# A change to a kernel

A Trainium2 kernel in Tile. Each change is traced through the code before it is run; then its result is given, and at the end why.

## The inputs

From the reference program:

~~~python
D_MODEL = 2048
BATCH = 1
SEQ = 512
DEPTH = 1
MIX_WIDTH = D_MODEL
ATTN_WIDTH = MIX_WIDTH // 2
LRU_WIDTH = MIX_WIDTH - ATTN_WIDTH
HEAD_DIM = 64
N_Q_HEADS = ATTN_WIDTH // HEAD_DIM
N_KV_HEADS = 4
Q_PER_KV = N_Q_HEADS // N_KV_HEADS
WINDOW = 128
BLOCK = 128
ROPE_THETA = 10000.0
LRU_BLOCK = 64
N_LRU_BLOCKS = LRU_WIDTH // LRU_BLOCK
CONV_WIDTH = 4
CONV_PAD_LEFT = 2
CONV_PAD_RIGHT = CONV_WIDTH - 1 - CONV_PAD_LEFT
LRU_C = 8.0
PEER_HEADS = 8
PEER_QDIM = 256
PEER_HALF = PEER_QDIM // 2
N_KEYS = 128
N_EXPERTS = N_KEYS * N_KEYS
PEER_TOPK = 16
PEER_CHUNK = 128
EPS = 1e-6
NEG = -1e30
Q_COLS = N_Q_HEADS * HEAD_DIM
KV_COLS = N_KV_HEADS * HEAD_DIM
IN_COLS = Q_COLS + 2 * KV_COLS + 2 * LRU_WIDTH
kernel_name = "hymba_swa_rglru_peer_encoder"
~~~

## The kernel

This version passes the check below. Parts that the changes do not touch are left out, as marked.

~~~python
from contextlib import ExitStack
import numpy as np
import concourse.bass as bass
import concourse.tile as tile
from concourse import mybir
from concourse._compat import with_exitstack
F32 = mybir.dt.float32
F32R = mybir.dt.float32r
I32 = mybir.dt.int32
U32 = mybir.dt.uint32
AF = mybir.ActivationFunctionType
ALU = mybir.AluOpType
AX = mybir.AxisListType
PSUM = bass.MemoryType.PSUM
DRAM = bass.MemoryType.DRAM
S = 512
D = 2048
KD = D // 128
NT = S // 128
EPS = 1e-6
NEG = -1e30
NQ = 16
NKV = 4
HD = 64
NH = 8
TOPK = 16
NSLOT = NH * TOPK
NBLK = 128
GRP = 4
# ... lines 30 to 38 stand in the diff
LEAD = 1
NB = 4
G_AHEAD = 3
N_TRANS = 6
G_STEPS = [(tt, t) for tt in range(1, NT) for t in range(NB1 if tt == 1 else 0, 128, NB)]
C_GMIX = 0
C_CW = 16
C_CB = 48
C_BA = 56
C_BX = 72
C_LAM = 88
C_GA = 104
# ... lines 51 to 68 stand in the diff
            tasks += [("lists", 3)]
        tasks += [("g", n)]
    hooks, ticks_on, since = [], False, 0.0
    pe, dve, act = 0.0, 4.0, 0.0
    while tasks:
        if len(hooks) % 4 == 0:
            dve, act = dve + 2.35, act + 2.4
# ... lines 76 to 82 stand in the diff
            t = tasks.pop(0)
            if t[0] == "g":
                cost, arg = ((1.37, 2.2, 1.22), (2.06, 0.6, 1.22))[t[1] % 2], t[1]
            elif t[0] == "pre":
                cost, arg = (1.8, 0.6, 0.0), t[1]
            elif t[0] == "lists":
                cost, arg = (0.0, 0.5, 0.9), t[1]
            elif t[0] in ("soft_a", "soft_b"):
                cost, arg = (t[2], 0.5, 0.0), t[1]
            else:
                cost, arg = t[1:], None
# ... lines 94 to 103 stand in the diff
    nbg = -(-len(hooks) // 4)
    hooks += [[] for _ in range(4 * nbg - len(hooks))]
    lead0 = nbg + N_TRANS
    done, runs, order = lead0, [], [("u", b) for b in range(lead0)]
    order += [("w", b) for b in range(PR + LEAD)]
    for g in range(NP - 1):
        b0 = (g + 1) * PR
        r = NBLK - done if g == NP - 2 else min(max(3, b0 + PR + LEAD - done), NBLK - done)
        todo, run = list(range(b0 + LEAD, b0 + PR)), []
        if g:
            order.append(("w", b0))
        for i in range(r):
            ready = [b for b in todo if b < done + i]
# ... lines 117 to 125 left out
    for kind, b in order:
        if kind == "u":
            seen.append(b)
        elif b < seen[-1] - 1:
            spilled.add(b)
# ... lines 131 to 156 left out
):
    nc = tc.nc
    V, A, P, T = nc.vector, nc.scalar, nc.gpsimd, nc.tensor
    def pool(name, bufs=1, side="left", **kw):
        es = ExitStack()
        p = es.enter_context(tc.tile_pool(name=name, bufs=bufs, side=side, reuse_waits="tile", **kw))
        ctx.callback(es.close)
        return p, es.close
    ctx.enter_context(tc.manual_schedule())
    hooks, lead0, runs, spilled = stage_plan()
    const, _ = pool("const")
    rawp, _ = pool("raw", bufs=2)
    hip, _ = pool("hi", bufs=2)
    lop, _ = pool("lo", bufs=2)
    stat, _ = pool("stat", bufs=2)
    psA = ctx.enter_context(tc.tile_pool(name="psA", bufs=4, space=PSUM))
    psB = ctx.enter_context(tc.tile_pool(name="psB", bufs=2, space=PSUM))
    psC = ctx.enter_context(tc.tile_pool(name="psC", bufs=2, space=PSUM))
# ... lines 175 to 180 stand in the diff
    id_sb = const.tile([128, 128], F32, name="id_sb")
    io_sb = const.tile([128, 128], F32, name="io_sb")
    eps_sb = const.tile([128, 1], F32, name="eps_sb")
    cols_sb = const.tile([128, NCOL], F32, name="cols_sb")
    def col(c):
        return cols_sb[:, c:c + 1]
    srcs = []
    w1_order = [0, 2]
    for ct in range(2, 8):
        w1_order += [2 * ct - 3, 2 * ct]
    w1_order += [13, 15]
    for i in w1_order:
        srcs.append((w1[i], "p k c -> p (k c)"))
# ... lines 194 to 223 left out
    def load(i):
        if i >= len(srcs) or i in raws:
            return
        src, how = srcs[i]
        raw = rawp.tile([128, D], F32, tag="raw", name="raw")
        if how is None:
            nc.sync.dma_start(out=raw, in_=src)
        else:
            nc.sync.dma_start(out=raw, in_=src.rearrange(how))
        raws[i] = raw
    def split(i):
        load(i)
        raw = raws.pop(i)
        if i < N3 and i % 3 == 2:
            hi = st["xp"].tile([128, D], F32R, tag="hi", name="hi")
            lo = st["xp"].tile([128, D], F32R, tag="lo", name="lo")
        else:
            hi = hip.tile([128, D], F32R, tag="hi", name="hi")
            lo = lop.tile([128, D], F32R, tag="lo", name="lo")
# ... lines 243 to 249 left out
    def flush_lo():
        while pend_lo:
            e, lo, raw, hi = pend_lo.pop(0)
            for en, c in ((e, slice(0, D)),) if e else ((V, slice(0, D // 2)), (P, slice(D // 2, D))):
# ... lines 254 to 265 left out
    def mm3(ps, ah, al, bh, bl, first, last):
        T.matmul(ps, ah, bh, start=first, stop=False)
        T.matmul(ps, ah, bl, start=False, stop=False)
        T.matmul(ps, al, bh, start=False, stop=last)
    def rstd_of(ssq, n, w=1):
        r = stat.tile([128, w], F32, tag=f"rstd{w}", name="rstd")
        A.activation(out=r, in_=ssq, func=AF.Sqrt, scale=1.0 / n, bias=eps_sb)
        V.reciprocal(out=r, in_=r)
        return r
    xgp, xg_close = pool("xg")
    ytl, ytl_close = pool("ytl", side="right")
    hx, hx_close = pool("hx", side="right")
    st["xp"] = hx
    xsp, xs_close = pool("xs", bufs=4, side="right")
    xh = xgp.tile([128, KD, S], F32R, name="xh")
    xl = xgp.tile([128, KD, S], F32R, name="xl")
    ylh = ytl.tile([128, 8, S], F32R, name="ylh")
    yll = ytl.tile([128, 8, S], F32R, name="yll")
    rstd = const.tile([128, NT], F32, name="rstd")
    rstd8 = const.tile([128, NT], F32, name="rstd8")
# ... lines 286 to 292 stand in the diff
    load(0)
    for kk in range(4):
        nc.sync.dma_start(out=xraw[0][:, kk, :], in_=xt[0, :, kk, :])
    nc.sync.dma_start(out=xraw[1], in_=xt[1])
    load(1)
    for u in (2, 3):
        nc.sync.dma_start(out=xraw[u], in_=xt[u])
    P.dma_start(out=id_sb, in_=ident)
    P.dma_start(out=io_sb, in_=iota)
    ones = const.tile([128, 1], F32, name="ones")
    sp2 = const.tile([128, 16], F32, name="sp2")
    sp4 = const.tile([128, 16], F32, name="sp4")
    hb = const.tile([128, 32], F32, name="hb")
    nl = const.tile([128, 16], F32, name="nl")
    sg = const.tile([128, 16], F32, name="sg")
    t1 = const.tile([128, 16], F32, name="t1")
    t2 = const.tile([128, 16], F32, name="t2")
    lam = cols_sb[:, C_LAM:C_LAM + 16]
    P.memset(ones, 1.0)
    V.tensor_scalar(out=nl, in0=lam, scalar1=-1.0, scalar2=None, op0=ALU.mult)
    V.tensor_tensor(sg, lam, nl, op=ALU.min)
    A.activation(out=sg, in_=sg, func=AF.Sigmoid)
    V.tensor_scalar(out=hb, in0=cols_sb[:, C_BA:C_BA + 32], scalar1=0.5, scalar2=None, op0=ALU.mult)
    V.tensor_scalar(out=t1, in0=sg, scalar1=-1.0, scalar2=2.0, op0=ALU.mult, op1=ALU.add)
    V.reciprocal(out=t1, in_=t1)
    V.tensor_tensor(t1, t1, sg, op=ALU.mult)
    V.tensor_tensor(t2, t1, t1, op=ALU.mult)
    V.tensor_scalar(out=sp2, in0=t2, scalar1=1.0 / 17, scalar2=None, op0=ALU.mult)
    for n in (15, 13, 11, 9, 7, 5, 3):
        V.scalar_tensor_tensor(out=sp2, in0=sp2, scalar=1.0 / n, in1=t2, op0=ALU.add, op1=ALU.mult)
    V.scalar_tensor_tensor(out=sp2, in0=sp2, scalar=1.0, in1=t1, op0=ALU.add, op1=ALU.mult)
    V.tensor_scalar(out=nl, in0=nl, scalar1=0.0, scalar2=None, op0=ALU.max)
    V.scalar_tensor_tensor(out=sp2, in0=sp2, scalar=2.0, in1=nl, op0=ALU.mult, op1=ALU.add)
    V.tensor_scalar(out=sp2, in0=sp2, scalar1=2.0, scalar2=None, op0=ALU.mult)
    V.tensor_scalar(out=sp4, in0=sp2, scalar1=-2.0, scalar2=None, op0=ALU.mult)
# ... lines 328 to 338 left out
    xt_split(2)
    xt_split(3)
    ahead(3)
    ssq = stat.tile([128, NT], F32, name="ssq")
    for tt in range(NT):
        raw = xsp.tile([128, D], F32, tag="xs", name="xs")
        nc.sync.dma_start(out=raw, in_=x[tt * 128:(tt + 1) * 128, :])
        A.activation(out=raw, in_=raw, func=AF.Square, accum_out=ssq[:, tt:tt + 1])
    load(3)
    load(4)
    r4 = rstd_of(ssq, D, NT)
    V.tensor_copy(rstd, r4)
# ... lines 351 to 358 stand in the diff
    gwt = [lru1.tile([128, 4, 128], F32, name=f"gwt{i}") for i in range(2)]
    ysum = lru1.tile([128, S], F32, name="ysum")
    xrp = lru1.tile([128, S + 3], F32, name="xrp")
    P.memset(xrp, 0.0)
    for g in gwt:
        P.memset(g, 0.0)
    def load_gw(ct):
        t = gwt[ct % 2]
        P.dma_start(out=t[0:64, :, 0:64], in_=gw[ct, 0:64])
        P.dma_start(out=t[64:128, :, 64:128], in_=gw[ct, 64:128])
    load_gw(0)
    load_gw(1)
    rbs = []
    for tt in range(NT):
        rb = lru2.tile([128, 128], F32, tag="rb", name="rb", bufs=NT)
        V.tensor_scalar(out=rb, in0=id_sb, scalar1=0.0, scalar2=rstd[:, tt:tt + 1], op0=ALU.mult, op1=ALU.add)
        rbs.append(rb)
    def proj_cm(n=3):
        hi, lo = take(n)
        ps = psB.tile([128, S], F32, tag="B", name="ps_cm")
        for k in range(KD):
            c = slice(k * 128, (k + 1) * 128)
# ... lines 381 to 383 left out
    def lru_conv(ct, ps):
        V.tensor_tensor(xrp[:, 2:2 + S], ps, rbc, op=ALU.mult)
        cv = lru2.tile([128, S], F32, tag="cv", name="cv", bufs=2)
        V.tensor_scalar(out=cv, in0=xrp[:, 0:S], scalar1=col(C_CW + ct), scalar2=col(C_CB + ct),
                        op0=ALU.mult, op1=ALU.add)
        for j in range(1, 4):
            V.scalar_tensor_tensor(out=cv, in0=xrp[:, j:j + S], scalar=col(C_CW + 8 * j + ct),
                                   in1=cv, op0=ALU.mult, op1=ALU.add)
        cvs[ct] = cv
    def lru_gates(ct):
        gps = []
        for g in range(4):
            p = psA.tile([128, S], F32, tag="A", name=f"ps_gate{g}")
            T.matmul(p, gwt[ct % 2][:, g, :], cvs[ct], start=True, stop=True)
# ... lines 398 to 426 left out
    def add_ysq():
        while ysqs:
            V.tensor_tensor(ysum, ysum, ysqs.pop(), op=ALU.add)
    def lru_scan(ct):
        q = seqs.pop(ct)
        cv = cvs.pop(ct)
        for e, ti, s, w in q:
            V.scalar_tensor_tensor(out=s, in0=e, scalar=1.0, in1=s, op0=ALU.add, op1=ALU.mult)
        for e, ti, s, w in q:
            V.scalar_tensor_tensor(out=w, in0=e, scalar=1.0, in1=w, op0=ALU.add, op1=ALU.mult)
        for e, ti, s, w in q:
            V.scalar_tensor_tensor(out=ti, in0=ti, scalar=1.0, in1=cv, op0=ALU.add, op1=ALU.mult)
        for e, ti, s, w in q:
            V.tensor_scalar(out=s, in0=s, scalar1=-1.0, scalar2=1.0, op0=ALU.mult, op1=ALU.add)
        for e, ti, s, w in q:
            V.scalar_tensor_tensor(out=w, in0=w, scalar=0.5, in1=ti, op0=ALU.mult, op1=ALU.mult)
        for d, (e, ti, s, w) in enumerate(q):
            sl = (slice(None), slice(None, None, -1)) if d else (slice(None), slice(None))
            V.tensor_tensor_scan(out=e[sl], data0=s[sl], data1=w[sl], initial=0.0, op0=ALU.mult, op1=ALU.add)
        h = lru2.tile([128, S], F32, tag="h", name="h", bufs=2)
        V.tensor_tensor(h, q[0][0], q[1][0], op=ALU.add)
        hs[ct] = h
    def lru_gelu(ct):
        A.activation(out=gls[ct], in_=gls[ct], func=AF.Gelu_apprx_tanh)
    def lru_out(ct):
        y, gl = hs.pop(ct), gls.pop(ct)
        V.tensor_tensor(y, y, gl, op=ALU.mult)
# ... lines 454 to 459 left out
        A.activation(out=ylh[:, ct, :], in_=y, func=AF.Copy, scale=col(C_GB + ct))
        V.scalar_tensor_tensor(out=yll[:, ct, :], in0=y, scalar=col(C_GB + ct),
                               in1=ylh[:, ct, :].bitcast(F32), op0=ALU.mult, op1=ALU.subtract)
    def gate_in(ct, ps):
        gl = lru2.tile([128, S], F32, tag="gl", name="gl", bufs=2)
        V.tensor_tensor(gl, ps, rbc, op=ALU.mult)
        gls[ct] = gl
    w01 = [take(2), take(2)]
    ps_0, ps_1 = [psA.tile([128, S], F32, tag="A", name="ps_cm") for _ in range(2)]
    for i, u in ((0, 0), (0, 1), (1, 0), (1, 1), (0, 2), (1, 2), (0, 3), (1, 3)):
        for k in range(4 * u, 4 * u + 4):
            c = slice(k * 128, (k + 1) * 128)
            mm3((ps_0, ps_1)[i], w01[i][0][:, c], w01[i][1][:, c], xh[:, k, :], xl[:, k, :], k == 0, k == KD - 1)
    ps_g = proj_cm(2)
    ps_rb = psC.tile([128, S], F32, tag="C", name="ps_rb")
    for tt in range(NT):
        T.matmul(ps_rb[:, tt * 128:(tt + 1) * 128], rbs[tt], id_sb, start=True, stop=True)
# ... lines 477 to 504 left out
    def piece(c_units, lh, ll, outer=None, hook=None, banks="AAAA"):
        ps = [(psB if b == "B" else psA).tile([128, 512], F32, tag=b, name=f"ps_p{tt}") for tt, b in enumerate(banks)]
        nk = 4 * c_units
        for kq in range(c_units):
# ... lines 509 to 514 left out
            for n, (kk, tt) in enumerate(todo):
# ... lines 516 to 518 left out
                c = slice(kk * 512, (kk + 1) * 512)
# ... lines 520 to 530 left out
    ps_y = psC.tile([128, NT], F32, tag="C", name="ps_y")
    for tt in range(NT):
        T.matmul(ps_y[:, tt:tt + 1], ysum[:, tt * 128:(tt + 1) * 128], ones, start=True, stop=True)
# ... lines 534 to 551 left out
    P.dma_start(out=sink_sb, in_=sink.to_broadcast([128, NQ]))
    def do_rope(src, nh, tt, dst):
        def bc(i):
            return rope_sb[:, i, tt, :].unsqueeze(1).to_broadcast([128, nh, 32])
        s4 = src.rearrange("p (h two d) -> p h two d", two=2, d=32)
        x1, x2 = s4[:, :, 0, :], s4[:, :, 1, :]
        a = rop.tile([128, nh, 32], F32, tag="ra", name="ra")
        b = rop.tile([128, nh, 32], F32, tag="rb", name="rb")
        V.tensor_tensor(a, x1, bc(0), op=ALU.mult)
        P.tensor_tensor(b, x2, bc(1), op=ALU.mult)
# ... lines 562 to 564 left out
        V.tensor_tensor(a2, x2, bc(0), op=ALU.mult)
        P.tensor_tensor(b2, x1, bc(1), op=ALU.mult)
        V.tensor_tensor(dst[:, :, 32:64], a2, b2, op=ALU.add)
    def transposes(src, n, dst):
        pt = psC.tile([128, 512], F32, tag="C", name="pt")
        for j in range(n):
            T.transpose(pt[:, j * 128:(j + 1) * 128], src[:, j * 128:(j + 1) * 128], id_sb)
# ... lines 572 to 574 left out
        A.activation(out=s[:, 0:256], in_=ps[:, 0:256], func=AF.Copy, scale=rstd[:, tt:tt + 1])
        A.activation(out=vt[:, tt, :], in_=ps[:, 256:512], func=AF.Copy, scale=rstd[:, tt:tt + 1])
# ... lines 577 to 584 left out
        A.activation(out=s, in_=ps, func=AF.Copy, scale=rstd8[:, tt:tt + 1])
# ... lines 586 to 591 left out
    _, ps = next(gen)
# ... lines 593 to 596 left out
        for kq, ps in gen:
# ... lines 598 to 603 left out
    ps_l0 = [psA.tile([128, 512], F32, tag="A", name=f"ps_l{tt}") for tt in range(NT)]
    late.append(todo.pop(0)())
    hi, lo = take()
    for kk in range(4):
        cc = slice(kk * 512, (kk + 1) * 512)
        for tt in range(NT):
            d = slice(tt * 128, (tt + 1) * 128)
# ... lines 611 to 618 left out
    x20p, _ = pool("x20")
    x2p, x2_close = pool("x2")
# ... lines 621 to 623 left out
    x2 = [x20p.tile([128, D], F32, name="x2_0")]
    for tt in (3, 2, 1):
        x2.insert(1, x2p.tile([128, D], F32, name=f"x2_{tt}"))
    yah = yta.tile([128, 8, S], F32R, name="yah")
    yal = yta.tile([128, 8, S], F32R, name="yal")
    for tt in range(NT):
        P.dma_start(out=x2[tt], in_=x[tt * 128:(tt + 1) * 128, :])
# ... lines 631 to 633 left out
    def att_scores(n, pr):
# ... lines 635 to 637 left out
        for hh in range(2):
            ps = psB.tile([128, 512], F32, tag="B", name="ps_s")
            pl = slice(hh * 64, hh * 64 + 64)
            T.matmul(ps[:, 0:nk], qT[pl, pr, n * 128:(n + 1) * 128],
                     kT[pl, pr // 2, k0 * 128:k0 * 128 + nk], start=True, stop=True)
            mo = (k0 - n + 1) * 128
            V.tensor_tensor(s[:, hh, 0:nk], ps[:, 0:nk], mask_sb[:, mo:mo + nk], op=ALU.add)
        m = att.tile([128, 2], F32, tag="m", name="m_att", bufs=4)
        es = att.tile([128, 2], F32, tag="es", name="es", bufs=4)
        skv = sink_sb[:, 2 * pr:2 * pr + 2]
        V.tensor_reduce(out=m, in_=s[:, :, 0:nk], op=ALU.max, axis=AX.X)
        V.tensor_tensor(m, m, skv, op=ALU.max)
        V.tensor_tensor(es, skv, m, op=ALU.subtract)
        V.tensor_scalar(out=m, in0=m, scalar1=-1.0, scalar2=None, op0=ALU.mult)
        return dict(n=n, pr=pr, s=s, m=m, es=es, k0=k0, nk=nk)
# ... lines 653 to 655 left out
        A.activation(out=es, in_=es, func=AF.Exp)
# ... lines 657 to 660 left out
    def att_tr(f):
# ... lines 662 to 664 left out
        for hh in range(2):
            pt = psC.tile([128, 512], F32, tag="C", name="pt_att")
            for b in range(nb):
                T.transpose(pt[:, b * 128:(b + 1) * 128], s[:, hh, b * 128:(b + 1) * 128], id_sb)
# ... lines 669 to 671 left out
    def att_pv(f):
        n, pr, den, es, k0, nb = f["n"], f["pr"], f["den"], f["es"], f["k0"], f["nk"] // 128
        ps = psB.tile([128, 512], F32, tag="B", name="ps_o")
        kv = pr // 2
        for hh in range(2):
            for b in range(nb):
                T.matmul(ps[:, hh * 64:hh * 64 + 64], f["p"][hh][:, b * 128:(b + 1) * 128],
                         vt[:, k0 + b, kv * 64:kv * 64 + 64], start=(b == 0), stop=(b == nb - 1))
        V.tensor_tensor(den, den, es, op=ALU.add)
        V.reciprocal(out=den, in_=den)
        if pr == 0:
            y_cur[n] = att1.tile([128, 8, 2, HD], F32, tag="ya", name="y_att")
        V.tensor_tensor(y_cur[n][:, pr], ps[:, 0:128].rearrange("p (a b) -> p a b", a=2),
                        den.unsqueeze(2).to_broadcast([128, 2, HD]), op=ALU.mult)
# ... lines 686 to 691 left out
    def att_yt(n, y, q):
        pt = psC.tile([128, 512], F32, tag="C", name="pt_y")
        for j in range(4):
            T.transpose(pt[:, j * 128:(j + 1) * 128], y[:, (4 * q + j) * 128:(4 * q + j + 1) * 128], id_sb)
        yt = att1.tile([128, 4, 128], F32, tag="yt", name="yt")
        V.tensor_tensor(yt, pt.rearrange("p (j t) -> p j t", j=4),
                        cols_sb[:, C_GA + 4 * q:C_GA + 4 * q + 4].unsqueeze(2).to_broadcast([128, 4, 128]),
                        op=ALU.mult)
        d = (slice(None), slice(4 * q, 4 * q + 4), slice(n * 128, (n + 1) * 128))
        A.copy(yah[d], yt)
        V.tensor_tensor(yal[d], yt, yah[d].bitcast(F32), op=ALU.subtract)
    def att_gen():
        prev = []
        outs = []
        for n in range(NT):
            for pr in range(8):
                f = att_scores(n, pr)
# ... lines 709 to 714 left out
                if len(prev) > 3:
                    g = prev.pop(0)
                    att_pv(g)
                    if g["pr"] == 7:
# ... lines 719 to 736 left out
    def add_tile0(c, tt, p, r):
        d = x2[tt][:, c * 512:(c + 1) * 512]
        V.scalar_tensor_tensor(out=d, in0=p, scalar=r[:, tt:tt + 1], in1=d, op0=ALU.mult, op1=ALU.add)
    ag = att_gen()
    for c in range(4):
        ps = ps_l0 if c == 0 else [psA.tile([128, 512], F32, tag="A", name=f"ps_l{tt}") for tt in range(NT)]
        for kq in range(2):
# ... lines 744 to 746 left out
            for kk in range(4):
                k = 4 * kq + kk
                cc = slice(kk * 512, (kk + 1) * 512)
                for tt in range(NT):
                    d = slice(tt * 128, (tt + 1) * 128)
# ... lines 752 to 755 left out
    for _ in ag:
        pass
    V.tensor_reduce(out=ssqa, in_=ssqh, op=ALU.add, axis=AX.X)
# ... lines 759 to 764 left out
    xnp, _ = pool("xn", side="right")
    H1 = xnp.tile([128, KD, DW], F32R, name="H1")
    L1 = xnp.tile([128, KD, DW], F32R, name="L1")
    uap, _ = pool("ua", bufs=3, side="right")
    gbp, gb_close = pool("gb", side="right")
    gbc = gbp.tile([128, D], F32, name="gbc")
    P.dma_start(out=gbc, in_=g_ffn.to_broadcast([128, D]))
    sq4 = gbp.tile([128, NT, 4], F32, name="sq4")
    jk4 = gbp.tile([128, 512], F32, name="jk4")
    def sq_piece(c, tt):
        A.activation(out=jk4, in_=x2[tt][:, c * 512:(c + 1) * 512], func=AF.Square, accum_out=sq4[:, tt, c:c + 1])
    def add_tile(c, tt, p, r):
        d = x2[tt][:, c * 512:(c + 1) * 512]
        V.scalar_tensor_tensor(out=d, in0=p, scalar=r[:, tt:tt + 1], in1=d, op0=ALU.mult, op1=ALU.add)
        sq_piece(c, tt)
    def norm_tile(tt):
        xn = gbp.tile([128, D], F32, tag="xn", name="xn", bufs=3)
        sq = stat.tile([128, 1], F32, tag="sqx", name="sqx")
        V.tensor_reduce(out=sq, in_=sq4[:, tt, :], op=ALU.add, axis=AX.X)
        r = rstd_of(sq, D)
        if tt:
            A.dma_start(out=x2d[(tt - 1) * 128:tt * 128, :], in_=x2[tt])
        h0, h1 = slice(0, 1024), slice(1024, 2048)
        V.scalar_tensor_tensor(out=xn[:, h0], in0=x2[tt][:, h0], scalar=r, in1=gbc[:, h0],
                               op0=ALU.mult, op1=ALU.mult)
        A.activation(out=xn[:, h1], in_=x2[tt][:, h1], func=AF.Copy, scale=r)
        P.tensor_tensor(xn[:, h1], xn[:, h1], gbc[:, h1], op=ALU.mult)
        if tt == 0:
            P.dma_start(out=xnd[0:128, :], in_=xn)
        if tt == 1:
            P.dma_start(out=xnd[128:128 + NB1, :], in_=xn[0:NB1, :])
        return xn
    def xnt_tile(tt, xn, p0=psB, t0="B"):
        for q in range(4):
            pt = (p0, psC)[q % 2].tile([128, 512], F32, tag=(t0, "C")[q % 2], name="pt_x")
            for j in range(4):
                T.transpose(pt[:, j * 128:(j + 1) * 128], xn[:, (4 * q + j) * 128:(4 * q + j + 1) * 128], id_sb)
            if tt == 0:
                hd, ld = H0[:, 4 * q:4 * q + 4, :], L0[:, 4 * q:4 * q + 4, :]
            else:
                d = slice((tt - 1) * 128, tt * 128)
# ... lines 806 to 809 left out
    def mm_z(tt, w, kq):
        d = slice(tt * 128, (tt + 1) * 128)
        for kk in range(4):
            k, cc = 4 * kq + kk, slice(kk * 512, (kk + 1) * 512)
# ... lines 814 to 818 left out
        for kq, ps in piece(2, xsl(yah), xsl(yal)):
# ... lines 820 to 836 left out
    xnt_tile(1, xn1, psA, "A")
# ... lines 838 to 846 left out
    lst, _ = pool("lst")
    idx1 = lst.tile([128, NB1], I32, name="idx1")
    gate1 = lst.tile([128, NB1], F32, name="gate1")
# ... lines 850 to 853 left out
    ef = lst.tile([128, NSLOT], F32, name="ef")
    i1f = lst2.tile([128, NT, NSLOT], F32, name="i1f")
    i2f = lst2.tile([128, NT, NSLOT], F32, name="i2f")
    gts = lst2.tile([128, NT, NSLOT], F32, name="gts")
# ... lines 858 to 862 left out
    def xh_of(t0, t1):
        return lambda k, tt: t0[:, k, :] if tt == 0 else t1[:, k, (tt - 1) * 128:tt * 128]
# ... lines 865 to 867 left out
    xnp, _ = pool("xn0", side="right")
    gat, _ = pool("gat", bufs=3, side="right")
    rt1, rt1_close = pool("rt1")
    rt2, rt2_close = pool("rt2", bufs=2)
    sk_sb = rt1.tile([128, 16, 128], F32, name="sk_sb")
    P.dma_start(out=sk_sb, in_=sk)
    io16 = io_sb[:, 0:16].unsqueeze(1).to_broadcast([128, 32, 16])
    cand = rt1.tile([128, 2, 112], F32, name="cand")
    V.memset(cand, -3.0e38)
    def top16(srcs_):
        for src, val, ind in srcs_:
            V.max(out=val[:, 0:8], in_=src)
        for src, val, ind in srcs_:
            V.max_index(out=ind[:, 0:8], in_max=val[:, 0:8], in_values=src)
        for src, val, ind in srcs_:
            V.match_replace(out=src, in_to_replace=val[:, 0:8], in_values=src, imm_value=-3.0e38)
        for src, val, ind in srcs_:
            V.max(out=val[:, 8:16], in_=src)
        for src, val, ind in srcs_:
            V.max_index(out=ind[:, 8:16], in_max=val[:, 8:16], in_values=src)
# ... lines 888 to 890 left out
    def route_tr():
        if queue:
            c, tt, q = queue.pop(0)
            qt = rt1.tile([128, 4, 128], F32, tag="qt", name="qt")
            transposes(q, 4, qt)
            cur["sc"] = (c, tt, qt)
    def route_sc():
        if "sc" in cur:
            c, tt, qt = cur.pop("sc")
            ps = psS[0].tile([128, 512], F32, tag=psS[1], name="ps_sc")
            for j in range(4):
                T.matmul(ps[:, j * 128:(j + 1) * 128], qt[:, j, :], sk_sb[:, 4 * c + j, :], start=True, stop=True)
            sc = rt2.tile([128, 4, 128], F32, tag="sc", name="sc")
            A.copy(sc.rearrange("p a b -> p (a b)"), ps)
            tv = rt2.tile([128, 4, 16], F32, tag="tv", name="tv")
            ti = rt2.tile([128, 4, 16], U32, tag="ti", name="ti")
            tf = rt2.tile([128, 4, 16], F32, tag="tf", name="tf")
            top16([(sc[:, j, :], tv[:, j, :], ti[:, j, :]) for j in range(4)])
            V.tensor_copy(tf, ti)
            cur["pair"] = (c, tt, tv, tf)
    def route_pair():
        if "pair" not in cur:
            return
        c, tt, tv, tf = cur.pop("pair")
        v4 = tv.rearrange("p (h s) k -> p h s k", s=2)
        V.tensor_tensor(cand[:, :, 0:64].rearrange("p h (a b) -> p h a b", a=4),
                        v4[:, :, 0, 0:4].unsqueeze(3).to_broadcast([128, 2, 4, 16]),
                        v4[:, :, 1, :].unsqueeze(2).to_broadcast([128, 2, 4, 16]), op=ALU.add)
        V.tensor_tensor(cand[:, :, 64:112].rearrange("p h (b a) -> p h b a", b=3)[:, :, :, 0:12],
                        v4[:, :, 0, 4:16].unsqueeze(2).to_broadcast([128, 2, 3, 12]),
                        v4[:, :, 1, 0:3].unsqueeze(3).to_broadcast([128, 2, 3, 12]), op=ALU.add)
        pos = rt2.tile([128, 2, 16], U32, tag="pos", name="pos")
        h0 = 2 * c * 16
        top16([(cand[:, h, :], gts[:, tt, h0 + 16 * h:h0 + 16 * h + 16], pos[:, h, :]) for h in range(2)])
        pa = rt2.tile([128, 2, 32], U32, tag="pa", name="pa")
        pf = rt2.tile([128, 2, 32], F32, tag="pf", name="pf")
        ab = rt2.tile([128, 3, 32], F32, tag="ab", name="ab")
        pos2 = pos.rearrange("p a b -> p (a b)")
        V.tensor_scalar(out=pa[:, 0, :], in0=pos2, scalar1=4, scalar2=None, op0=ALU.logical_shift_right)
        V.tensor_scalar(out=pa[:, 1, :], in0=pos2, scalar1=15, scalar2=None, op0=ALU.bitwise_and)
        V.tensor_copy(pf, pa)
        V.scalar_tensor_tensor(out=ab[:, 2, :], in0=pf[:, 1, :], scalar=4.0, in1=pf[:, 0, :],
                               op0=ALU.add, op1=ALU.subtract)
        V.scalar_tensor_tensor(out=ab[:, 0, :], in0=pf[:, 0, :], scalar=3.5, in1=ab[:, 2, :],
                               op0=ALU.is_ge, op1=ALU.mult)
        P.tensor_tensor(ab[:, 1, :], pf[:, 1, :], ab[:, 0, :], op=ALU.subtract)
        P.tensor_tensor(ab[:, 0, :], pf[:, 0, :], ab[:, 0, :], op=ALU.add)
        fs = []
        for s, dst in ((0, i1f), (1, i2f)):
            eq = rt2.tile([128, 32, 16], F32, tag=f"eq{s}", name="eq")
            P.tensor_tensor(eq, ab[:, s, :].unsqueeze(2).to_broadcast([128, 32, 16]), io16, op=ALU.subtract)
            fs.append((dst[:, tt, h0:h0 + 32], eq, tf, s))
        cur["pick"] = fs
    def route_sum():
        for d, eq in cur.pop("sum", ()):
            V.tensor_reduce(out=d, in_=eq, op=ALU.add, axis=AX.X)
    def route_pick():
        if "pick" not in cur:
            return
        fs = cur.pop("pick")
        for d, eq, tf, s in fs:
            A.activation(out=eq, in_=eq, func=AF.Abs)
            A.activation(out=eq, in_=eq, func=AF.Relu, scale=-1.0, bias=1.0)
            for h in range(2):
                P.tensor_tensor(eq[:, 16 * h:16 * h + 16, :], eq[:, 16 * h:16 * h + 16, :],
                                tf[:, 2 * h + s, :].unsqueeze(1).to_broadcast([128, 16, 16]), op=ALU.mult)
        cur["sum"] = [(d, eq) for d, eq, tf, s in fs]
    def route_hook(kq, n):
        if n == -1:
            route_pair()
            flush_lo()
            route_sum()
        elif n == 0:
            route_tr()
        elif n == 1:
            route_sc()
# ... lines 967 to 971 left out
        for kq, ps in pc:
# ... lines 973 to 978 left out
    def softmax_a(t0, t1):
        g3 = gts[:, t0:t1, :].rearrange("p t (h k) -> p (t h) k", h=NH)
        n = (t1 - t0) * NH
        sm = lst2.tile([128, n], F32, name=f"sm{t0}")
        sms[t0] = (g3, n, sm)
        V.tensor_reduce(out=sm, in_=g3, op=ALU.max, axis=AX.X)
        V.tensor_tensor(g3, g3, sm.unsqueeze(2).to_broadcast([128, n, TOPK]), op=ALU.subtract)
        A.activation(out=gts[:, t0:t1, :], in_=gts[:, t0:t1, :], func=AF.Exp)
    def softmax_b(t0):
        g3, n, sm = sms.pop(t0)
        V.tensor_reduce(out=sm, in_=g3, op=ALU.add, axis=AX.X)
        V.reciprocal(out=sm, in_=sm)
        V.tensor_tensor(g3, g3, sm.unsqueeze(2).to_broadcast([128, n, TOPK]), op=ALU.mult)
    def g_lists(tt):
        lt = lst2.tile([128, 3, 128], F32, tag="lt", name="lt", bufs=2)
        pt = psC.tile([128, 512], F32, tag="C", name="pt_l")
        for j, src in enumerate((i1f, i2f, gts)):
            T.transpose(pt[:, j * 128:(j + 1) * 128], src[:, tt, :], id_sb)
# ... lines 997 to 1000 left out
    def u_block(b, hook=None, beside=None):
# ... lines 1002 to 1004 left out
        ps = psB.tile([128, 512], F32, tag="B", name="ps_u")
        for k in range(KD):
            c = slice(k * 128, (k + 1) * 128)
            mm3(ps[:, 0:TD], hi[:, c], lo[:, c], H1[:, k, NB1:], L1[:, k, NB1:], k == 0, k == KD - 1)
            if hook and k % 4 == 3:
                flush_lo()
                hook()
        ga = uap.tile([128, TD], F32, tag="ga", name="ga")
        A.activation(out=ga, in_=ps[:, 0:TD], func=AF.Gelu_apprx_tanh)
        if b in ad_at:
            A.dma_start(out=ad[ad_at[b]], in_=ga)
        else:
            acts[b] = ga
# ... lines 1018 to 1031 stand in the diff
            g = gat.tile([128, D], F32, tag="gat", name="g" + kind)
            P.indirect_dma_start(out=g, out_offset=None, in_=u_emb if kind == "u" else v_emb,
                                 in_offset=bass.IndirectOffsetOnAxis(ap=ix, axis=0))
            return g
        def u_step(g, h, k):
            if k == 0:
                a_t[h] = lst.tile([128, TOPK], F32, tag="act", name="act", bufs=2)
            V.scalar_tensor_tensor(out=g, in0=g, scalar=1.0, in1=xs_t["x"], op0=ALU.mult, op1=ALU.mult,
                                   accum_out=a_t[h][:, k:k + 1])
            if k == TOPK - 1:
                act_step(h)
        def act_step(h):
            w = lst.tile([128, TOPK], F32, tag="w", name="w", bufs=3)
            A.activation(out=w, in_=a_t.pop(h), func=AF.Gelu_apprx_tanh)
            gt = gate0[:, h * TOPK:(h + 1) * TOPK] if h < NH else gate1[:, (h - NH) * TOPK:(h - NH + 1) * TOPK]
            V.tensor_tensor(w, w, gt, op=ALU.mult)
            w_t[h] = w
# ... lines 1049 to 1068 stand in the diff
        for n, (kind, h, k) in enumerate(seq):
# ... lines 1070 to 1079 stand in the diff
    def g_one(lt, ta, j):
        o = gst["oh"].tile([128, NB, 128], F32, tag="AB"[j], name="oh" + "AB"[j], bufs=G_AHEAD + 2 - j)
        V.tensor_tensor(o, io_sb.unsqueeze(1).to_broadcast([128, NB, 128]),
                        lt[:, j, ta:ta + NB].unsqueeze(2).to_broadcast([128, NB, 128]), op=ALU.is_equal)
        return o
    def g_onehots(n):
        if n < len(G_STEPS):
            tm, ta = G_STEPS[n]
            As[n] = g_one(lts[tm], ta, 0)
            if n % 2 == 0:
                V.tensor_tensor(As[n], As[n], lts[tm][:, 2, ta:ta + NB].unsqueeze(2).to_broadcast([128, NB, 128]),
                                op=ALU.mult)
# ... lines 1092 to 1105 left out
    def g_step(n):
# ... lines 1107 to 1110 left out
        at, o = divmod((tt - 1) * 128 + ta - NB1, TB)
        if o == 0:
            gst["stg"] = gst["p"].tile([128, NBLK, TB], F32, tag="stg", name="stg")
        ps = psA.tile([128, NB, 128], F32, tag="A", name="ps_G")
        for t in range(NB):
            T.matmul(ps[:, t, :], B[:, t, :], Ao[:, t, :], start=True, stop=True)
        evac.append((gst["stg"], o, ps, gd[:, at] if o + NB == TB else None))
    def soft_b(t0):
        softmax_b(t0)
        if t0 == 0:
            V.tensor_copy(gate0, gts[:, 0, :])
            V.scalar_tensor_tensor(out=ef, in0=i1f[:, 0, :], scalar=128.0, in1=i2f[:, 0, :],
                                   op0=ALU.mult, op1=ALU.add)
            V.tensor_copy(idx, ef)
        elif t0 == 1:
            V.scalar_tensor_tensor(out=ef[0:NB1], in0=i1f[0:NB1, 1, :], scalar=128.0, in1=i2f[0:NB1, 1, :],
# ... lines 1127 to 1153 stand in the diff
    flush_lo()
    psS[:] = [psA, "A"]
    for b in range(lead0 - N_TRANS):
        hk = iter(hooks[4 * b:4 * b + 4])
        def hook():
            for name, arg in next(hk):
                do[name](arg)
        u_block(b, hook)
    flush_evac(0)
    gst["close"]()
    gst["oh_close"]()
    lst2_close()
    accp, _ = pool("acc")
    wp, _ = pool("w", bufs=PR + LEAD)
    gp, _ = pool("G", bufs=2)
    grp, _ = pool("gr", bufs=3)
    acc = accp.tile([128, KD, TD], F32, name="acc")
# ... lines 1171 to 1178 left out
    def load_g(g):
        if g < NG:
            Gs[g] = gp.tile([128, NTB, GRP, TB], F32, tag="G", name="G")
            nc.sync.dma_start(out=Gs[g], in_=gd[:, :, g * GRP:(g + 1) * GRP, :])
    def weigh(b):
        G, j = Gs[b // GRP], b % GRP
        ga = back_t.pop(b) if b in back_t else acts.pop(b)
        ga3 = ga.rearrange("p (a t) -> p a t", t=TB)
# ... lines 1187 to 1190 left out
        V.tensor_tensor(Wl, ga, Wh.bitcast(F32), op=ALU.subtract)
# ... lines 1192 to 1196 left out
    due = {"now": 0.0, "per": (2 * (NSLOT + NB1) - ticks["n"]) / (2 * NBLK - PR - lead0 + N_TRANS)}
# ... lines 1198 to 1212 left out
    for i in range(N_TRANS):
        ws = ((), (), (), range(3), range(3, 6), range(6, PR + LEAD))[i]
        u_block(lead0 - N_TRANS + i, beside=lambda: beside(ws))
        if i == 0:
            for _ in range(3):
# ... lines 1218 to 1221 left out
    def v_unit(g, c, ws, gather=True):
# ... lines 1223 to 1225 left out
        for s in range(2):
            ps = psA.tile([128, 512], F32, tag="A", name="ps_v")
            for j in range(PR):
                cc = slice(j * 256 + s * 128, j * 256 + s * 128 + 128)
                Wh, Wl = Ws[g * PR + j]
                T.matmul(ps[:, 0:TD], hi[:, cc], Wh, start=j == 0, stop=False)
                T.matmul(ps[:, 0:TD], hi[:, cc], Wl, start=False, stop=False)
                T.matmul(ps[:, 0:TD], lo[:, cc], Wh, start=False, stop=j == PR - 1)
            pss.append(ps)
        return pss
    def v_evict(g, c, pss):
        for s, ps in enumerate(pss):
            d = acc[:, 2 * c + s, :]
            if g == 0:
                A.copy(d, ps[:, 0:TD])
            else:
                V.tensor_tensor(d, ps[:, 0:TD], d, op=ALU.add)
    gf_t = {}
    def final_gen():
        gf_t["sq"] = stat.tile([128, NT + 1, 4], F32, name="sqf")
        o1 = gat.tile([128, D], F32, tag="gat", name="o1")
        gf_t["o"] = [gat.tile([128, D], F32, tag="gat", name="o") for _ in DEN[1:]]
        A.dma_start(out=o1[0:NB1], in_=x2d[0:NB1, :])
        xv = H1.rearrange("p k t -> p (k t)").bitcast(F32)
        gf_t["xr"] = []
        for i, (r0, n) in enumerate(DEN):
            v = xv[:, i * D:(i + 1) * D]
            nc.sync.dma_start(out=v[0:n], in_=x2d[r0:r0 + n, :])
            gf_t["xr"].append(v)
        yield
# ... lines 1256 to 1267 stand in the diff
                d = slice(c * 512, (c + 1) * 512)
                jk = jk_tile()
                A.activation(out=jk[0:n], in_=o[0:n, d], func=AF.Square, accum_out=gf_t["sq"][0:n, i, c:c + 1])
            r = out_rstd(i, n)
            yield
            V.scalar_tensor_tensor(out=o[0:n], in0=o[0:n], scalar=r[0:n], in1=gf[0:n], op0=ALU.mult, op1=ALU.mult)
            nc.sync.dma_start(out=out[r0:r0 + n, :], in_=o[0:n])
            if i == 1:
                gf_t["o"].append(gat.tile([128, D], F32, tag="gat", name="o"))
            yield
    def jk_tile():
        t = gp.tile([128, NTB, GRP, TB], F32, tag="G", name="jk")
        return t.rearrange("p a g t -> p (a g t)")[:, 0:512]
    def out_rstd(i, n):
        sq = stat.tile([128, 1], F32, tag="sqx", name="sqo")
        V.tensor_reduce(out=sq[0:n], in_=gf_t["sq"][0:n, i, :], op=ALU.add, axis=AX.X)
        r = stat.tile([128, 1], F32, tag="rstd1", name="rstd")
        A.activation(out=r[0:n], in_=sq[0:n], func=AF.Sqrt, scale=1.0 / D, bias=eps_sb[0:n])
        V.reciprocal(out=r[0:n], in_=r[0:n])
        return r
    DEN = ((NB1, 128 - NB1), (128, 128), (256, 128))
    def out_piece(i, c, o, n):
        d = slice(c * 512, (c + 1) * 512)
        jk = jk_tile()
        A.activation(out=jk[0:n], in_=o[0:n, d], func=AF.Square, accum_out=gf_t["sq"][0:n, i, c:c + 1])
        P.tensor_tensor(o[0:n, d], o[0:n, d], gf_t["gf"][0:n, d], op=ALU.mult)
    def out_tile(i, o, r0, n):
        r = out_rstd(i, n)
        h0, h1 = slice(0, 1024), slice(1024, 2048)
        V.tensor_scalar(out=o[0:n, h0], in0=o[0:n, h0], scalar1=r[0:n], scalar2=None, op0=ALU.mult)
        nc.sync.dma_start(out=out[r0:r0 + n, h0], in_=o[0:n, h0])
        A.activation(out=o[0:n, h1], in_=o[0:n, h1], func=AF.Copy, scale=r[0:n])
        A.dma_start(out=out[r0:r0 + n, h1], in_=o[0:n, h1])
    def final(q):
        d = slice(q * 512, (q + 1) * 512)
        for i, (r0, n) in enumerate(DEN):
            t0 = r0 - NB1
            pt = (psB, psC)[i % 2].tile([128, 512], F32, tag="BC"[i % 2], name="pt_f")
            for j in range(4):
                T.transpose(pt[0:n, j * 128:(j + 1) * 128], acc[:, 4 * q + j, t0:t0 + n], id_sb)
            o = gf_t["o"][i]
            V.tensor_tensor(o[0:n, d], pt[0:n], gf_t["xr"][i][0:n, d], op=ALU.add)
            out_piece(2 + i, q, o, n)
    ub = lead0
    for g in range(NP):
# ... lines 1313 to 1327 left out
        if g == NP - 2:
            for _ in gg:
# ... lines 1330 to 1332 left out
    for _ in fin:
# ... lines 1334 to 1336 left out
    for i, (r0, n) in enumerate(DEN):
        out_tile(2 + i, gf_t["o"][i], 128 + r0, n)
def _layout(inp):
# ... lines 1340 to 1345 left out
    r["xt"] = x.T.reshape(4, 4, 128, S).transpose(0, 2, 1, 3)
    def cm(v):
        return v.reshape(-1, 128).T
# ... lines 1349 to 1352 left out
    ], axis=1)
    xr = w_in[:, 2560:3584].reshape(KD, 128, 8, 128).transpose(2, 1, 0, 3)
    xg = w_in[:, 1536:2560].reshape(KD, 128, 8, 128).transpose(2, 1, 0, 3)
    r["w1"] = np.stack([xr, xg], axis=1).reshape(16, 128, KD, 128)
# ... lines 1357 to 1365 left out
    s = np.stack([a["sub_k1"][0], a["sub_k2"][0]], axis=1)
    r["sk"] = s.transpose(3, 0, 1, 2).reshape(128, 16, 128)
    r["u_t"] = a["u_emb"][0].reshape(NBLK, 128, KD, 128).transpose(0, 3, 2, 1).reshape(NBLK, 128, D)
    r["u_emb"] = a["u_emb"][0]
    r["v_emb"] = a["v_emb"][0]
    r["v_t"] = a["v_emb"][0].reshape(NP, PR, 128, 8, 256).transpose(0, 3, 2, 1, 4).reshape(NP, 8, 128, D)
    r["g_ffn"] = a["g_ffn"].reshape(1, D)
    r["g_final"] = a["g_final"].reshape(1, D)
# ... lines 1374 to 1379 left out
    r["mask"] = np.concatenate([np.where(j >= i, 0.0, NEG), np.zeros((128, 128)), np.where(j <= i, 0.0, NEG)],
                               axis=1).astype(f)
# ... lines 1382 to 1384 left out
_OUTS = [((S, D), "float32")]
def kernel(**inputs):
# ... lines 1387 to 1391 left out
    for name in _INS:
        a = lay[name]
        arrays[f"in_{name}_dram"] = a
        args.append(nc.dram_tensor(f"in_{name}_dram", a.shape, mybir.dt.from_np(a.dtype), kind="ExternalInput").ap())
    for i, (shape, dtype) in enumerate(_OUTS):
        dt = mybir.dt.from_np(np.dtype(dtype))
        args.append(nc.dram_tensor(f"out_{i}_dram", shape, dt, kind="ExternalOutput").ap())
# ... lines 1399 to 1401 left out
    return r.results[0]["out_0_dram"].reshape(1, S, D)
~~~

## The check

Each version is built for the chip and then run in the instruction-level simulator with its race detector on. The run must end, and the outputs must be finite and agree with the reference within bounds. A version can fail by a data race, a semaphore race, a deadlock, NaN or inf, wrong values, a read of memory that it has not written, or a refusal by the build. The simulator fills memory that was never written with NaN and refuses most reads of bytes that still belong to an earlier tile. Tile gives a tile its slot at its first write; tiles of one tag take their slots in the order in which the code first writes them, while other ready work may be reordered; a deadlock over slots is found when the kernel is built.

## Change 1, to the kernel above

~~~diff
--- before.py
+++ after.py
@@ -30,9 +30,11 @@
 NG = NBLK // GRP
 DT = 3
 DW = DT * 128
-NB1 = 32
+NBA = 32
+NBB = 16
+NB1 = NBA + NBB
 TD = DW - NB1
-TB = 32
+TB = 28
 NTB = TD // TB
 PR = 8
 NP = NBLK // PR
@@ -51,18 +53,13 @@
 C_GB = 112
 NCOL = 120
 def stage_plan():
-    tasks = []
-    for r in range(6):
-        tasks += [("pair", 6.9, 0.0, 0.0)]
-        if r < 4:
-            tasks += [("tr", 0.0, 0.6, 0.6), ("sc", 6.8, 0.6, 1.3)]
-        if r < 5:
-            tasks += [("pick", 0.0, 2.5, 0.0)]
-        tasks += {2: [("soft_a", 0, 0.9), ("soft_b", 0, 1.5), ("prime", 0.0, 0.0, 0.0)],
-                  3: [("soft_a", 1, 0.9), ("soft_b", 1, 1.5)],
-                  4: [("rep", 0.8, 0.0, 0.7)],
-                  5: [("soft_a", 2, 1.7), ("free", 0.0, 0.0, 0.0), ("lists", 1), ("soft_b", 2, 1.7),
-                      ("lists", 2)]}.get(r, [])
+    tr, sc, pick = ("tr", 0.0, 0.6, 0.6), ("sc", 6.8, 0.6, 1.3), ("pick", 0.0, 2.5, 0.0)
+    pair, total = ("pair", 5.5, 0.0, 0.0), ("sum", 1.4, 0.0, 0.0)
+    tasks = [tr, pair, total, sc, pick, pair, total, pick, tr, sc, total,
+             ("soft_a", 0, 0.9), ("soft_b", 0, 1.5), ("prime", 0.0, 0.0, 0.0), pair, pick, tr, sc, total,
+             ("soft_a", 1, 0.9), ("soft_b", 1, 1.0), pair, pick, ("rep", 1.6, 0.0, 1.4), tr, sc, total,
+             pair, pick, ("lists", 1), total, ("soft_a", 2, 1.7), ("free", 0.0, 0.0, 0.0), ("soft_b", 2, 1.7),
+             ("lists", 2)]
     tasks += [("pre", m) for m in range(G_AHEAD + 1)]
     for n in range(len(G_STEPS)):
         if G_STEPS[min(n + G_AHEAD + 2, len(G_STEPS) - 1)] == (3, 0):
@@ -76,7 +73,7 @@
         pe += 1.94
         cur = []
         while tasks and max(dve, act) <= pe:
-            if ticks_on and since >= 3.5:
+            if ticks_on and since >= (2.5 if tasks[0][0] != "g" else 3.5):
                 cur.append(("tick", None))
                 dve, since = dve + 2.35, 0.0
                 continue
@@ -94,10 +91,10 @@
             cur.append((t[0], arg))
             dve, act, pe = dve + cost[0], act + cost[1], pe + cost[2]
             if t[0] == "prime":
-                ticks_on, since = True, -9.0
+                ticks_on, since = True, -6.0
             if ticks_on:
                 since += cost[0]
-            if t[0] in ("tr", "soft_a", "lists") or t[0] == "g" and t[1] % 2:
+            if t[0] in ("tr", "soft_a", "lists", "pair") or t[0] == "g" and t[1] % 2:
                 break
         dve, act = max(dve, pe - 2), max(act, pe - 2)
         hooks.append(cur)
@@ -175,6 +172,7 @@
     dram = ctx.enter_context(tc.tile_pool(name="dram", bufs=1, space=DRAM))
     gd = dram.tile([128, NTB, NBLK, TB], F32, name="gd")
     x2d = dram.tile([DW, D], F32, name="x2d")
+    x0d = dram.tile([128, D], F32, name="x0d")
     xnd = dram.tile([128 + NB1, D], F32, name="xnd")
     ad = dram.tile([len(spilled), 128, TD], F32, name="ad")
     ad_at = {b: i for i, b in enumerate(sorted(spilled))}
@@ -286,7 +284,8 @@
     rstdb = const.tile([128, NT], F32, name="rstdb")
     rstda = const.tile([128, NT], F32, name="rstda")
     rep1 = const.tile([128, 128], F32, name="rep1")
-    sum1 = const.tile([128, NB1], F32, name="sum1")
+    sums = const.tile([128, 2, NB1], F32, name="sums")
+    pick8 = const.tile([128, 8], F32, name="pick8")
     nc.sync.dma_start(out=cols_sb, in_=cols)
     V.memset(eps_sb, EPS)
     xraw = [xsp.tile([128, 4, S], F32, tag="xs", name="xs") for u in range(4)]
@@ -351,8 +350,13 @@
     V.tensor_scalar(out=rstd8, in0=r4, scalar1=HD ** -0.5, scalar2=None, op0=ALU.mult)
     xs_close()
     for q in range(4):
-        V.tensor_copy(rep1[:, NB1 * q:NB1 * (q + 1)], id_sb[:, 0:NB1])
-    V.tensor_reduce(out=sum1, in_=id_sb.rearrange("p (q t) -> p t q", q=4), op=ALU.add, axis=AX.X)
+        V.tensor_copy(rep1[0:32, 32 * q:32 * (q + 1)], id_sb[0:32, 0:32])
+    for q in range(8):
+        V.tensor_copy(rep1[32:64, 16 * q:16 * (q + 1)], id_sb[32:64, 32:48])
+    V.memset(sums, 0.0)
+    V.tensor_reduce(out=sums[:, 0, 0:NBA], in_=id_sb.rearrange("p (q t) -> p t q", q=4), op=ALU.add, axis=AX.X)
+    V.tensor_reduce(out=sums[:, 1, NBA:NB1], in_=id_sb.rearrange("p (q t) -> p t q", q=8), op=ALU.add, axis=AX.X)
+    V.tensor_reduce(out=pick8, in_=id_sb.rearrange("p (q t) -> p q t", q=8), op=ALU.add, axis=AX.X)
     lru1, lru1_close = pool("lru1", side="right")
     lru2, lru2_close = pool("lru2", bufs=1, side="right")
     rbc = lru1.tile([128, S], F32, name="rbc")
@@ -1018,14 +1022,14 @@
     def gather_gen():
         a_t, w_t = {}, {}
         xs_t = {}
-        acc1 = {}
         def load_x(h):
             xs_t["x"] = t = xnp.tile([128, D], F32, tag="x", name="xng")
             if h == 0:
                 A.dma_start(out=t, in_=xnd[0:128, :])
             else:
-                for q in range(4):
-                    A.dma_start(out=t[NB1 * q:NB1 * (q + 1)], in_=xnd[128:128 + NB1, :])
+                r0, n = (128, NBA) if h == NH else (128 + NBA, NBB)
+                for q in range(128 // n):
+                    A.dma_start(out=t[n * q:n * (q + 1)], in_=xnd[r0:r0 + n, :])
         def issue(kind, h, k):
             s = h * TOPK + k
             ix = idx[:, s:s + 1] if h < NH else idx1[:, s - NSLOT:s - NSLOT + 1]
@@ -1049,20 +1053,26 @@
         def v_step(g, h, k):
             wk = w_t[h][:, k:k + 1]
             if h == NH and k == 0:
-                acc1["a"] = xnp.tile([128, D], F32, tag="x", name="acc1")
-                V.tensor_scalar(out=acc1["a"], in0=g, scalar1=wk, scalar2=None, op0=ALU.mult)
+                out1["acc"] = xnp.tile([128, D], F32, tag="x", name="acc1")
+            d = out1["acc"] if h in (NH, NH + 1) else x2[0]
+            if h >= NH and k == 0 and h != NH + 1:
+                V.tensor_scalar(out=d, in0=g, scalar1=wk, scalar2=None, op0=ALU.mult)
             else:
-                d = x2[0] if h < NH else acc1["a"]
                 V.scalar_tensor_tensor(out=d, in0=g, scalar=wk, in1=d, op0=ALU.mult, op1=ALU.add)
+            if h == NH - 1 and k == TOPK - 1:
+                A.dma_start(out=x0d, in_=x2[0])
         seq = []
         for h in range(NH):
             seq += [f for k in range(TOPK) for f in (("u", h, k), ("v", h - 1, k)) if f[1] >= 0]
         seq += [("v", NH - 1, k) for k in range(6)]
-        for k in range(TOPK - 6):
-            seq += [("u", NH, k), ("v", NH - 1, k + 6)]
-        seq += [("u", NH, k) for k in range(TOPK - 6, TOPK)]
-        seq += [("u", NH + 1, k) for k in range(TOPK)]
-        seq += [("v", h, k) for h in (NH, NH + 1) for k in range(TOPK)]
+        for h in (NH, NH + 1):
+            for k in range(TOPK):
+                seq += [("u", h, k)]
+                if k in (5, 11):
+                    seq += [("v", NH - 1, 6 + 2 * (h - NH) + (k > 5))]
+        seq += [("v", NH - 1, k) for k in range(10, TOPK)]
+        seq += [("u", NH + 2, k) for k in range(TOPK)]
+        seq += [("v", h, k) for h in (NH, NH + 1, NH + 2) for k in range(TOPK)]
         load_x(0)
         tiles = [issue(*f) for f in seq[:2]]
         yield
@@ -1070,10 +1080,9 @@
             if n + 2 < len(seq):
                 tiles.append(issue(*seq[n + 2]))
             (u_step if kind == "u" else v_step)(tiles.pop(0), h, k)
-            if (kind, h, k) == ("v", NH - 1, 0):
-                load_x(NH)
+            if (kind, h) == ("v", NH - 1) and k in (0, 10):
+                load_x(NH + k // 5)
             yield
-        out1["acc"] = acc1["a"]
     out1 = {}
     gg = gather_gen()
     As, Bs, evac, gst = {}, {}, [], {}
@@ -1127,27 +1136,34 @@
                                    op0=ALU.mult, op1=ALU.add)
     def rep_lists():
         pr = psC.tile([128, 512], F32, tag="C", name="pt_r")
-        T.matmul(pr[:, 0:128], rep1[0:NB1, :], ef[0:NB1], start=True, stop=True)
-        T.matmul(pr[:, 128:256], rep1[0:NB1, :], gts[0:NB1, 1, :], start=True, stop=True)
-        p4 = pr.rearrange("p (a m q) -> p a q m", a=4, q=4)
+        for g, r in enumerate((slice(0, NBA), slice(NBA, NB1))):
+            for j, src in enumerate((ef[r], gts[r, 1, :])):
+                c = (2 * g + j) * 128
+                T.matmul(pr[:, c:c + 128], rep1[r, :], src, start=True, stop=True)
+        p4 = pr[:, 0:256].rearrange("p (a m q) -> p a q m", a=2, q=4)
         for q in range(4):
-            r = slice(NB1 * q, NB1 * (q + 1))
-            V.tensor_copy(idx1[r], p4[r, 0, q, :])
-            V.tensor_copy(gate1[r], p4[r, 1, q, :])
+            r = slice(NBA * q, NBA * (q + 1))
+            V.tensor_copy(idx1[r, 0:32], p4[r, 0, q, :])
+            V.tensor_copy(gate1[r, 0:32], p4[r, 1, q, :])
+        tmp = rt2.tile([128, 4, 128], F32, tag="sc", name="tmp8")
+        t3 = tmp[:, 0:2, :].rearrange("p a (m q) -> p (a m) q", q=8)
+        V.tensor_tensor(t3, pr[:, 256:512].rearrange("p (m q) -> p m q", q=8),
+                        pick8.unsqueeze(1).to_broadcast([128, 32, 8]), op=ALU.mult)
+        t1 = rt2.tile([128, 4, 16], F32, tag="tv", name="tmp1")
+        V.tensor_reduce(out=t1[:, 0:2, :].rearrange("p a b -> p (a b)"), in_=t3, op=ALU.add, axis=AX.X)
+        V.tensor_copy(idx1[:, 32:48], t1[:, 0, :])
+        V.tensor_copy(gate1[:, 32:48], t1[:, 1, :])
     ticks = {"n": 0}
     def step():
         ticks["n"] += 1
         next(gg, None)
-    def pair_sum():
-        route_pair()
-        route_sum()
     def free_rt():
         rt2_close()
         rt1_close()
         h0_close()
         gst["oh"], gst["oh_close"] = pool("oh")
         gst["p"], gst["close"] = pool("gst", bufs=2)
-    do = {"pair": lambda _: pair_sum(), "tr": lambda _: route_tr(), "sc": lambda _: route_sc(),
+    do = {"pair": lambda _: route_pair(), "sum": lambda _: route_sum(), "tr": lambda _: route_tr(), "sc": lambda _: route_sc(),
           "pick": lambda _: route_pick(), "soft_a": lambda t: softmax_a(t, (1, 2, 4)[t]),
           "soft_b": soft_b, "free": lambda _: free_rt(), "g": g_step, "tick": lambda _: step(),
           "prime": lambda _: next(gg), "rep": lambda _: rep_lists(), "pre": g_onehots, "lists": lambda t: lts.update({t: g_lists(t)})}
@@ -1256,12 +1272,14 @@
         for c in range(4):
             d = slice(c * 512, (c + 1) * 512)
             ps = psC.tile([128, 512], F32, tag="C", name="ps_1")
-            T.matmul(ps[0:NB1], sum1, out1["acc"][:, d], start=True, stop=True)
+            T.matmul(ps[0:NB1], sums[:, 0, :], out1["acc"][:, d], start=True, stop=False)
+            T.matmul(ps[0:NB1], sums[:, 1, :], x2[0][:, d], start=False, stop=True)
             V.tensor_tensor(o1[0:NB1, d], ps[0:NB1], o1[0:NB1, d], op=ALU.add)
             if c == 1:
                 yield
         gf_t["gf"] = gf = xnp.tile([128, D], F32, tag="x", name="gf")
         P.dma_start(out=gf, in_=g_final.to_broadcast([128, D]))
+        A.dma_start(out=x2[0], in_=x0d)
         yield
         for o, i, r0, n in ((o1, 1, 128, NB1), (x2[0], 0, 0, 128)):
             for c in range(4):
~~~

### Trace

1. Hunks in order.
- Constants: `NBA`=32, `NBB`=16, `NB1` 32→48, `TD`=336, `TB`=28, `NTB`=12. These resize `gd`, `xnd`, `ad`, `idx1`, `gate1`, `ga`, `acc`, `stg`, `G` and `DEN`.
- `stage_plan`: explicit task list, "sum" split from "pair".
- Tick threshold 2.5 or 3.5.
- `since` -6 at prime; a break after "pair".
- DRAM tile `x0d` [128, D].
- `sum1` replaced by `sums` [128,2,48] and `pick8` [128,8].
- VectorE builds `rep1`, `sums`, `pick8` from `id_sb`.
- `load_x` gets two row groups; tag "x" of pool "xn0".
- `v_step`: head NH+2 accumulates into `x2[0]`, which is first saved to `x0d`.
- `seq` reordered, head NH+2 added.
- `load_x` at k=0 and k=10.
- `rep_lists`: four matmuls into `pr` (psC), tiles of tags "sc" and "tv" in `rt2`.
- `do` gains "sum".
- `final_gen`: two-matmul group in `ps_1`, reload of `x2[0]`.

2. Constants. 336/28 = 12. `G_STEPS` has (128−48)/4 + 32 + 32 = 84 steps, 7 per `stg` block; `o + NB == TB` holds at o=24. First step: `divmod(0+48-48, 28)` = (0,0). Last: tt=3, ta=124 gives 256+124−48 = 332 = (11,24), which flushes block 11. `jk_tile` holds 12·4·28 = 1344 ≥ 512 elements. `len(seq)`: 128+112+6+(32+4)+6+16+48 = 352 = 2·(128+48), matching `due`. The "v" of head 7 covers k=0..5, then 6,7,8,9, then 10..15, each once. Most tiles shrink: `stg` goes from 16 KiB to 14 KiB.

3. Routing order: does each stage find its input? `route_hook` for n>1 and the state on entry are left out. The old list begins pair, sum, tr, sc, pick. The new begins tr, pair, sum, sc. `tr` touches only `cur["sc"]` and `queue`. It could overwrite an unconsumed `cur["sc"]`, but the old r=0 also ran `tr` before any `sc`, and `pair` does not pop "sc". Name the pending pair P0 and the queue items Q1..Q4. New run: tr Q1; pair P0; sum (earlier pending); sc Q1; pick P0; pair Q1; sum P0; pick Q1; tr, sc Q2; sum Q1; soft 0. In the old list soft 0 followed r=2's pair+sum, with Q1 summed and Q2 paired. So tile 0 finishes with Q1 and the queue runs tiles 0,1,2,3. New: soft 0 follows sum Q1. Then pair Q2, pick Q2, tr/sc Q3, sum Q2, soft 1: tile 1 complete. Then pair Q3, pick Q3, rep, tr/sc Q4, sum Q3, pair Q4, pick Q4, lists 1, sum Q4, soft_a 2. Four `tr`, five `pair`, every stage consumed.

4. Pool slots in `rt2` (bufs=2). `eq` of P0 is summed after pair Q1 allocates the next: two live, two slots. In "rep", `tmp8` takes an "sc" slot and `tmp1` a "tv" slot. The `tv` of Q3 was last read by pair Q3, traced before rep, so nothing waits on later work. Rep precedes "free". No cycle appears here.

5. `rep1`. Rows 0:32 hold δ(p, m%32). Rows 32:64 get `id_sb[32:64, 32:48]` eight times, so row 32+j holds δ(j, m%16) and rows 48..63 are zero. Rows 64..127 stay unwritten; the matmuls read `rep1[0:32]` and `rep1[32:48]` only. Each copy starts input and output on the same quadrant boundary.

6. `sums` and `pick8`. `sums[p,0,t]` = δ(t, p%32) for t<32; `sums[p,1,32+t]` = δ(t, p%16); the rest is zero from the memset. `pick8[p,q]` = δ(q, p//16). All are written before use.

7. Values in `rep_lists`. `soft_b(1)` writes `ef[0:NB1]`, now 48 rows. Columns 256:384 hold `ef` of token 32+m%16, and 384:512 hold the gates. `t3[p,m,q]` = pr[256+8m+q]·pick8, reduced over q: partition p takes slot 8m+p//16 for m<16 (index) and the same slot of the gate for m≥16. Eight groups × 16 slots = 128 slots per token. `load_x(NH+2)` copies `xnd[160:176]` to rows 16q, so row p is token 32+p%16, in agreement. `xnd` has 176 rows and `norm_tile(1)` writes `xnd[128:176]`. `issue` with h=10 gives columns 32..47 of `idx1`; `act_step` slices `gate1[:, 32:48]`. The indices are exact in fp32.

8. Bank use in `rep_lists`. `pr` is [128,512] fp32, 2 KiB per partition, exactly one bank. Matmuls 0 and 1 read `rep1[0:32]`, `ef[0:32]` and `gts[0:32,1,:]` and write columns 0:256. Matmuls 2 and 3 read partitions 32:48 and write columns 256:512. The Trainium skill, "TensorE: Matmul & The Clock Gate", says the row tile position follows the start partition of `lhsT`/`rhs` and that matmuls in distinct row groups run concurrently. So matmul 1 sits on row tile 0 and matmul 2 on row tile 32, both 32-row tiles (K=32 and K=16). All four have M=128 and write all four quadrants of that bank.
Does anything order matmul 1 before matmul 2? They are adjacent on TensorE with no line between them. Their columns are disjoint, so there is no data dependency. Tile gives two TensorE instructions queue order only, which does not suffice across row tiles of one tiling mode that write one bank × quadrant; a separate PSUM tile per row tile avoids that. The Trainium skill, "PSUM — Partial Sum Buffer", states that different row tiles may not access one bank at once, that software must synchronise them, and that two such writes into one bank × quadrant raise `PSUM_COLLISION`. The old code used row tile 0 for both matmuls. In `att_scores` each `hh` takes its own `ps` tile, so the old kernel kept the two row tiles of one call in separate banks. The new pair is an unordered bank conflict.

9. Tag "x" (one slot). Order: x0, then `load_x(8)` after v(7,0), when u(7,15) is done. `load_x(10)` (10//5 = 2) follows v(7,10), after u(9,15). `acc1` is allocated at v(8,0), after u(10,15). `gf` follows the `ps_1` matmuls that last read `acc1`. Each writer follows the last reader of the previous tile.

10. `x2[0]`. It is saved to `x0d` after v(7,15), overwritten by `tensor_scalar` at v(10,0), read by the second `ps_1` matmul, then reloaded. All these accesses go through tracked tiles, so Tile orders them. v(9,0) takes the accumulate branch onto `acc1`, written at v(8,0). The `ps_1` group has K=128 on both matmuls, the same 48 partitions and columns, `start` on the first only; the zero columns of `sums` keep the two token groups apart.

11. Tick timing. Does a tick read `idx1` before rep writes it? The first such issue is seq entry 246, and only a handful of ticks fall between prime and rep. It does not.

12. Weighing. Values, slots and sizes close in steps 2–7 and 9–11. The one fault is step 8: two row tiles write the single bank of `pr` back to back on every schedule, during the routing hooks. The forecast is a PSUM bank conflict reported as a data race. A refusal of the same pattern at build time is the lesser possibility.

Verdict before the run: it fails with a data race (chance of passing: 27 in 100).

### Result

The version failed with a data race.

~~~text
PsumBankConflict: PSUM bank conflict (core 0): PE WRITE(pt_r_7702) and the earlier PE WRITE(pt_r_7702) both use PSUM bank 7, partitions 0-31, and nothing orders them: the earlier instruction is PE instruction #4098 and engine PE is only synchronized with PE instructions through #4000. PSUM collision: two Tensor Engine matmuls from different row tiles (stationary operands at SBUF partitions 0 and 32, tiling mode 32x128) write the same PSUM bank quadrant (partitions 0-127 and 0-127) without ordering. The PE array runs different row tiles of one tiling mode concurrently; on trn2 this is NRT error 1004 (PSUM_COLLISION) at 4 or more fp32 columns per matmul and silently wrong sums at 1-2 columns.
Prior Instruction I-7704 :  PE Matmult out=[dt.float32@pt_r_7702_set+128:[[512, 128], [1, 128]]] in=[dt.float32@gts_4912_set+128:[[512, 32], [1, 128]], dt.float32@rep1_112_set:[[128, 32], [1, 128]]] start_tensor_calc=True stop_tensor_calc=True tile_size=(32, 128) tile_position=(0, 0) 
Current Instruction I-7705 :  PE Matmult out=[dt.float32@pt_r_7702_set+256:[[512, 128], [1, 128]]] in=[dt.float32@ef_4909_set+4096:[[128, 16], [1, 128]], dt.float32@rep1_112_set+4096:[[128, 16], [1, 128]]] start_tensor_calc=True stop_tensor_calc=True tile_size=(32, 128) tile_position=(32, 0) 
~~~

## Trying a fix

Step 8 found this fault. I-7704 is `g` 0, `j` 1 (`gts`, row tile 0, column 128); I-7705 is `g` 1, `j` 0 (`ef`, row tile 32, column 256). Both write `pt_r` in bank 7. Each `g` needs its own PSUM tile.

~~~diff
--- before.py
+++ after.py
@@ -1136,10 +1136,10 @@
                                    op0=ALU.mult, op1=ALU.add)
     def rep_lists():
-        pr = psC.tile([128, 512], F32, tag="C", name="pt_r")
+        pr = [psC.tile([128, 512], F32, tag="C", name=f"pt_r{g}") for g in range(2)]
         for g, r in enumerate((slice(0, NBA), slice(NBA, NB1))):
             for j, src in enumerate((ef[r], gts[r, 1, :])):
-                c = (2 * g + j) * 128
-                T.matmul(pr[:, c:c + 128], rep1[r, :], src, start=True, stop=True)
-        p4 = pr[:, 0:256].rearrange("p (a m q) -> p a q m", a=2, q=4)
+                c = j * 128
+                T.matmul(pr[g][:, c:c + 128], rep1[r, :], src, start=True, stop=True)
+        p4 = pr[0][:, 0:256].rearrange("p (a m q) -> p a q m", a=2, q=4)
         for q in range(4):
             r = slice(NBA * q, NBA * (q + 1))
@@ -1148,5 +1148,5 @@
         tmp = rt2.tile([128, 4, 128], F32, tag="sc", name="tmp8")
         t3 = tmp[:, 0:2, :].rearrange("p a (m q) -> p (a m) q", q=8)
-        V.tensor_tensor(t3, pr[:, 256:512].rearrange("p (m q) -> p m q", q=8),
+        V.tensor_tensor(t3, pr[1][:, 0:256].rearrange("p (m q) -> p m q", q=8),
                         pick8.unsqueeze(1).to_broadcast([128, 32, 8]), op=ALU.mult)
         t1 = rt2.tile([128, 4, 16], F32, tag="tv", name="tmp1")
~~~

Each bank now receives two matmuls of one row tile, so no unordered pair of row tiles shares a bank. The two tiles fill both slots of `psC`; printed earlier users of tag "C" are evacuated before their helper ends, and VectorE reads release both here, so a slot deadlock is unlikely. PSUM space is unchanged. The risk is a later fault in the reordered gathers or the closing reload of `x2[0]`, which the first run never reached. Chance of passing: 85 in 100.

The patched version passed the check.

The run confirms that one PSUM tile per row tile removes the conflict and that no later fault shows in the simulator; the patched version was not run on a chip. The patch cures the fault. It gives up the spare slot of tag "C" while both tiles of `rep_lists` are live. That the earlier "C" tiles, those of `transposes`, `att_tr` and `xnt_tile` among them, are evacuated inside their helpers was guessed at left-out lines; `g_lists` first runs after `rep_lists`, and `ps_rb` and `ps_y` are written outside any helper. No other printed place needs mending.

## Why change 1 failed

Queue order between two TensorE writes to one bank × quadrant is not enough when they come from different row tiles of one tiling mode; the rule is in the Trainium skill, "PSUM — Partial Sum Buffer". Before the change both matmuls of `rep_lists` read `rep1[0:NB1, :]` from partition 0, so they shared a row tile. A chip would be harmed too: the same page reports an error from four fp32 columns per matmul, and these write more.

The trace in hindsight. The forecast was right, and step 8 decided it. The run settles step 12's doubt: the race detector reported the conflict, and the build did not refuse it. Step 3 rests on left-out lines for the state on entry, and step 11's "a handful of ticks" was not counted. The patched version leaves the lines of both steps unchanged and passed, so in the simulator neither hid a fault.

To carry over. When a change adds a matmul whose operands start at a new SBUF partition such as 32, check whether its PSUM output shares a bank with a neighbouring matmul from another row tile; disjoint columns do not separate them, while a PSUM tile per row tile does, and so would a synchronisation that ends the first write before the second starts.
